# A change to a kernel

A Trainium2 kernel in raw Bass. Each change is traced through the code before it is run; then its result is given, and at the end why.

## The inputs

From the reference program:

~~~python
D_MODEL = 1024
BATCH = 1
SEQ = 1024
DEPTH = 1
DA_HEADS = 4
DA_HEAD_DIM = 64
DA_V_DIM = 2 * DA_HEAD_DIM
DA_QK_WIDTH = DA_HEADS * 2 * DA_HEAD_DIM
DA_WIDTH = DA_HEADS * DA_V_DIM
Q_BLOCK = 128
HB_HEADS = 4
HB_HEAD_DIM = 64
HB_WIDTH = HB_HEADS * HB_HEAD_DIM
MAX_NEG_LOGIT = 80.0
GC_HEADS = 4
GC_KEY_DIM = 32
GC_VAL_DIM = 64
GC_KEY_WIDTH = GC_HEADS * GC_KEY_DIM
GC_WIDTH = GC_HEADS * GC_VAL_DIM
GC_GATE_RANK = 16
GC_GATE_NORMALIZER = 16.0
CHUNK = 64
N_BRANCH = 3
D_FF = 4 * D_MODEL
N_MOD = 6
EPS = 1e-6
IN_SIZES = (DA_QK_WIDTH, DA_QK_WIDTH, DA_WIDTH,
            HB_WIDTH, HB_WIDTH, HB_WIDTH, HB_WIDTH, HB_WIDTH,
            GC_KEY_WIDTH, GC_KEY_WIDTH, GC_WIDTH, GC_WIDTH,
            GC_GATE_RANK, GC_GATE_RANK,
            N_BRANCH * D_MODEL)
D_IN = (2 * DA_QK_WIDTH + DA_WIDTH + 5 * HB_WIDTH + 2 * GC_KEY_WIDTH + 2 * GC_WIDTH
        + 2 * GC_GATE_RANK + N_BRANCH * D_MODEL)
DEPTH_2 = 2
HEAD_DIM = 64
ROPE_THETA = 500000.0
GRID_W = 64
def setup_inputs(seed=0):
    out = dict(first_inputs(seed))
    for name, value in second_inputs(seed + 1).items():
        if name != "x":
            out[name + "_2"] = value
    return out
def setup_inputs(seed=0):
    import zlib
    import numpy as np
    out = dict(_drawn_inputs(seed))
    spreads = {}
    factors = {'diff_subln_g': 4.325,
     'hgrn_norm_g': 4.165,
     'gla_gate_b': 4.848,
     'gla_norm_g': 4.706,
     'norm_mix_2': 2.85,
     'even_gmlp_norm_2': 4.384,
     'even_b_spatial_2': 4.292,
     'odd_cq_norm_2': 8.0,
     'odd_ckv_norm_2': 8.0,
     'odd_dq_norm_2': 8.0,
     'odd_dk_norm_2': 8.0,
     'final_norm_2': 2.837}
    for name, (base, spread) in spreads.items():
        noise = np.random.default_rng([zlib.crc32(name.encode()), seed]).standard_normal(out[name].shape)
        drawn = base * np.exp(spread * noise) if base else spread * noise
        out[name] = __import__('jax').numpy.asarray(drawn.astype(out[name].dtype))
    for name, factor in factors.items():
        out[name] = (out[name] * factor).astype(out[name].dtype)
    return out
~~~

## The kernel

This version passes the check below. Parts that the changes do not touch are left out, as marked.

~~~python
import concourse.bass as bass
from concourse import mybir
from concourse.alu_op_type import AluOpType as ALU
from contextlib import ExitStack
import numpy as np
F32 = mybir.dt.float32
F32R = mybir.dt.float32r
U32 = mybir.dt.uint32
U8 = mybir.dt.uint8
ACT = mybir.ActivationFunctionType
AX = mybir.AxisListType
P = 128
S = 1024
D = 1024
NT = S // P
# ... lines 16 to 19 left out
RING = 4
# ... lines 21 to 26 left out
class Stage:
# ... lines 28 to 35 left out
    def sb(self, name, shape, dt=F32):
        tile = self.ctx.enter_context(self.nc.sbuf_tensor(f"{self.name}_{name}", shape, dt))
        fill_up(self.nc, self.ctx, f"{self.name}_{name}", int(np.prod(shape[1:])) * (1 if dt == U8 else 4))
        return tile
    def ps(self, name, shape):
        return self.ctx.enter_context(self.nc.psum_tensor(f"{self.name}_{name}", shape, F32))
# ... lines 42 to 58 left out
class Ring:
# ... lines 60 to 74 left out
    def wait(self, eng, g, i=0, per=0):
# ... lines 76 to 79 left out
    def feed(self, sp, upto=None):
        upto = min(self.used + RING if upto is None else upto, self.limit - self.shift)
# ... lines 82 to 98 left out
def fill_up(nc, ctx, name, size):
    if size % LINE:
        ctx.enter_context(nc.sbuf_tensor(f"{name}_fill", [P, LINE - size % LINE], U8))
def twin_buffer(nc, ctx, name, shape):
    with nc.sbuf_tensor(f"{name}_r", shape, F32R) as reduced:
        pass
    return ctx.enter_context(nc.sbuf_tensor(name, shape, F32)), reduced
# ... lines 106 to 113 left out
def mod_norm_stage(nc, m):
    with Stage(nc, "mod") as st:
# ... lines 116 to 123 left out
        ss, rs = st.sb("ss", [P, NT]), st.sb("rs", [P, NT])
# ... lines 125 to 263 left out
def group_squares(step, dve, x, tmp, ss):
    step(dve.tensor_tensor(tmp, x, x, ALU.mult))
    step(dve.tensor_reduce(ss, tmp, AX.X, ALU.add))
# ... lines 267 to 274 left out
class Attention:
    def __init__(self, st, units, maps, scale, bias=None):
        self.units, self.maps, self.scale, self.bias = units, maps, scale, bias
        self.n_sc = 2 * maps
        self.S = st.ps("scores", [P, 4, HALF])
# ... lines 280 to 303 left out
    def pe(self, pe, i, queries, keys, values, ident):
        U, M = self.units, self.maps
# ... lines 306 to 330 left out
    def act(self, act, i):
        U, M = self.units, self.maps
# ... lines 333 to 354 left out
    def dve_steps(self):
        U, M = self.units, self.maps
        return U * M * (0 if self.bias is not None else 1) + U * (2 if M == 2 else 0) + U
    def dve(self, dve, i, step, out, bias=None, minus_lam=None):
        U, M = self.units, self.maps
        for u in range(-1, U + 1):
# ... lines 361 to 384 left out
            if u >= 1:
# ... lines 386 to 388 left out
                src = self.O[:, w % 2, 0:dst.shape[-1]]
                if M == 2:
                    step(dve.nop())
                    dve.tensor_copy(dst, src).then_inc(self.out_done, 1)
                else:
                    c = w % 4
                    step(dve.reciprocal(self.ri[:, c:c + 1], self.rs[:, c:c + 1]))
                    dve.tensor_scalar(dst, src, self.ri[:, c:c + 1], None, ALU.mult).then_inc(self.out_done, 1)
LAM_INIT = 0.8 - 0.6
def turn_over(pe, psum, src, ident, done, free, tiles=range(KD)):
# ... lines 399 to 414 left out
def gemm_stage(nc, m, one, one_low, one_high, keys_by_class, table):
    with Stage(nc, "even_gemm") as st:
# ... lines 417 to 426 left out
        A, TP = st.ps("acc", [P, 4, HALF]), st.ps("tp", [P, 2, HALF])
        (par_in, w_cast, first_split, w_split, done, x_in, x_ready, xt_done, y_in, stepped) = (
            st.sem(s_) for s_ in ("par_in", "w_cast", "first_split", "w_split", "done", "x_in", "x_ready", "xt_done", "y_in",
# ... lines 430 to 436 left out
        params = [(cos, m["cos_even"]), (sin, m["sin_even"])]
# ... lines 438 to 440 left out
        tmp = st.sb("tmp", [P, 4, 32])
        block = st.block()
        @block.sync
        def _(sp):
# ... lines 445 to 447 left out
            for t_, src in params:
                sp.dma_start(t_[:], src).then_inc(par_in, 16)
# ... lines 450 to 458 left out
            for n in range(N + 1):
# ... lines 460 to 473 left out
                if n == ONE_IN:
                    for b in range(2):
                        sp.wait_ge(y_stored[b], 16 * len(range(b, NT, 2)))
                    sp.dma_start(one[:, :, :], m["qkT"][0:2, :, :].rearrange("a p n -> p a n")).then_inc(one_in, 16)
# ... lines 478 to 511 left out
        def _(act):
# ... lines 513 to 515 left out
            for n in range(N + 1):
# ... lines 517 to 529 left out
                if n == ONE_CAST:
                    act.wait_ge(one_in, 16)
                    act.activation(class_rows(one_high[:, 0, :]), class_by_class(one[:, 0, :]), ACT.Copy).then_inc(one_cast, 1)
                if n == ONE_CAST + 1:
                    act.activation(one_high[:, 1, :], one[:, 1, :], ACT.Copy).then_inc(one_cast, 1)
# ... lines 535 to 545 left out
        def _(dve):
# ... lines 547 to 556 left out
            dve.wait_ge(par_in, 16 * len(params))
# ... lines 558 to 583 left out
def odd_gemm_stage(nc, m):
    with Stage(nc, "odd_gemm") as st:
        QR, KR, RO = 256, 128, 32
# ... lines 587 to 595 left out
        rows, (tokens, y_high, y_low, gain) = m["oN"], last_rows(m, slots[2])
        row_junk = buf[:, slots[3], NT * LOW - D:NT * LOW]
# ... lines 598 to 600 left out
        keep_rope = m["oN"][:, 7, D - NT * RO:D].rearrange("p (t c) -> p t c", c=RO)
        sq6 = m["oN"][:, 7, 3 * WIDE - D:3 * WIDE - D + NB * P]
        c_high, c_low = m["oN_r"][:, 0:3, :], m["oN_r"][:, 3:6, :]
# ... lines 604 to 610 left out
        A, TP, CT = st.ps("acc", [P, 4, HALF]), st.ps("tp", [P, 2, HALF]), st.ps("ct", [P, 2, HALF])
        TH, R = TP[:, :, :].rearrange("p a (k n) -> p (a k) n", n=P), CT
        summed, added, squared, mean_in, x_root, h_ready, h_turned = (
            st.sem(s_) for s_ in ("summed", "added", "squared", "mean_in", "x_root", "h_ready", "h_turned"))
        x_stored = [st.sem(f"x_stored{t}") for t in range(NT)]
        (par_in, h_cast, h_split, w_cast, w_split, low_done, low_sq, low_ready, ct_done, ct_in, ct_used, done,
         x_in, sq_in, x_ready, xt_done, y_in, root_in, root, lroot_in, lroot, mla_in, mla_cast, stepped) = (
            st.sem(s_) for s_ in ("par_in", "h_cast", "h_split", "w_cast", "w_split", "low_done", "low_sq",
                                  "low_ready", "ct_done", "ct_in", "ct_used", "done", "x_in", "sq_in", "x_ready",
# ... lines 620 to 625 left out
        gq, gk = st.sb("gq", [P, 64]), st.sb("gk", [P, 64])
        gcq, gckv = st.sb("gcq", [P, QR]), st.sb("gckv", [P, KR])
        cos, sin = st.sb("cos", [P, NT * 16]), st.sb("sin", [P, NT * 16])
# ... lines 629 to 635 stand in the diff
            return t_[:, b, 0:KD * widths[s_]]
        def kn(ap):
            return ap.rearrange("p (k n) -> p k n", k=KD)
        @block.sync
        def _(sp):
            def load_w(s_):
                w = buf[:, slots[1 + s_], 0:KD * WIDE].rearrange("p (k n) -> p k n", k=KD)
                for to, g, of in ((slice(0, P), 2 * s_, slice(0, P)), (slice(P, 2 * P), 2 * s_ + 1, slice(0, P)),
# ... lines 644 to 654 stand in the diff
            for t in range(NT):
                sp.wait_ge(x_stored[t], 16)
            sp.wait_ge(low_done, NT)
# ... lines 658 to 678 left out
        def _(pe):
# ... lines 680 to 699 left out
                    ins.then_inc(summed, 1)
            def turn_h(t):
                pe.wait_ge(h_ready, t + 1)
# ... lines 703 to 709 stand in the diff
                    add_rows(t)
                if t == 3:
                    pe.wait_ge(w_split, 1)
# ... lines 713 to 717 left out
            for n in range(N + 1):
                if n < N:
                    s_, t = divmod(n, NT)
                    if t == 0:
                        pe.wait_ge(w_split, s_ + 2)
# ... lines 723 to 730 stand in the diff
                        ins = pe.transpose(CT[:, t // 4, (t % 4) * P:(t % 4 + 1) * P], low[:, t, j * P:(j + 1) * P],
                                           m["ident"][:])
                    ins.then_inc(ct_done, 1)
                if n >= 1:
# ... lines 735 to 738 left out
                    for j in range(NB):
                        ins = pe.transpose(TP[:, i % 2, j * P:(j + 1) * P], x[:, i % 3, j * P:(j + 1) * P],
                                           m["ident"][:])
                    ins.then_inc(xt_done, 1)
        @block.scalar
        def _(act):
            def square(t):
# ... lines 746 to 748 left out
                act.activation(row_junk, rows[:, t, :], ACT.Square, accum_out=ssx[:, t:t + 1]).then_inc(squared, 1)
# ... lines 750 to 752 left out
            def cast_h(t):
                act.wait_ge(h_turned, t + 1)
                act.activation(h_high[:, :, t * P:(t + 1) * P], TH, ACT.Copy).then_inc(h_cast, 1)
# ... lines 756 to 766 left out
            def low_take(t):
# ... lines 768 to 773 left out
                act.activation(junk[:, QR:QR + KR], A[:, t % 4, QR:QR + KR], ACT.Square, accum_out=ssl[:, 1, t:t + 1])\
                   .then_inc(low_sq, 1)
                if t:
# ... lines 777 to 782 stand in the diff
                    take_root(t - 1)
                if t < NT:
                    square(t)
                if t >= 4:
                    low_take(t - 4)
                if t == NT:
# ... lines 789 to 794 stand in the diff
                        act.wait_ge(xt_done, n - 2)
                        act.wait_ge(v_stored[n % 3], 16 * (n // 3))
                    act.wait_ge(done, n + 1)
                    act.activation(x[:, n % 3, :], A[:, (NT + n) % 4, 0:WIDE], ACT.Copy).then_inc(x_in, 1)
                    if n:
                        act.wait_ge(root_in, n)
# ... lines 801 to 809 stand in the diff
                    if i >= 2:
                        act.wait_ge(y_stored[i % 2], 16 * (i // 2))
                    act.activation(y[:, i % 2, :, :], TP[:, i % 2, 0:NB * P].rearrange("p (j n) -> p j n", n=P),
# ... lines 813 to 815 left out
                if n == MLA_AT:
                    act.wait_ge(mla_in, 12 * 16)
                    act.wait_ge(ct_done, 3)
                    act.activation(w_mla_high, w_mla, ACT.Copy).then_inc(mla_cast, 1)
        @block.vector
        def _(dve):
            step = Steps(dve, stepped)
            def add(t):
                dve.wait_ge(m["rows_in"][t], 16)
                for half in range(2):
                    cols = slice(half * HALF, (half + 1) * HALF)
                    dve.wait_ge(summed, 2 * t + half + 1)
                    ins = dve.tensor_tensor(rows[:, t, cols], rows[:, t, cols], R[:, half, :], ALU.add)
                ins.then_inc(added, 1)
            def mean(t):
                dve.wait_ge(squared, t + 1)
                dve.tensor_scalar(ssx[:, t:t + 1], ssx[:, t:t + 1], 1.0 / D, EPS, ALU.mult, ALU.add).then_inc(mean_in, 1)
            def norm(t):
# ... lines 834 to 841 stand in the diff
                dve.tensor_tensor(h_low[:, :, toks], TH, h_high[:, :, toks].bitcast(F32), ALU.subtract).then_inc(h_split, 1)
            def low_w(s_):
                dve.wait_ge(w_cast, s_ + 1)
                dve.tensor_tensor(w_of(buf_r, s_, slots[s_]), w_of(buf, s_, slots[s_]),
                                  w_of(w_high, s_, s_ % 2).bitcast(F32), ALU.subtract).then_inc(w_split, 1)
            def make_tables():
              dve.wait_ge(par_in, 16 * len(params))
              for a in range(2):
                for tables, angle in ((turned_cos, trig[2 * a]), (turned_sin, trig[2 * a + 1])):
                    for table, g in zip(tables, (gq, gk)):
                        cols = slice(32 * a, 32 * a + 32)
                        dve.tensor_tensor(table[:, :, cols].rearrange("p t (b c) -> p t b c", b=2),
                                          angle[:, :].rearrange("p (t c) -> p t c", c=16).unsqueeze(2)
                                          .to_broadcast([P, NT, 2, 16]),
                                          g[:, cols].rearrange("p (b c) -> p b c", b=2).unsqueeze(1)
                                          .to_broadcast([P, NT, 2, 16]), ALU.mult)
# ... lines 858 to 869 left out
            for t in range(NT + 5):
# ... lines 871 to 880 left out
                if t == 2:
                    low_w(0)
                if t == NT + 1:
# ... lines 884 to 895 stand in the diff
                if n:
                    dve.wait_ge(x_ready, n)
                dve.wait_ge(x_in, n + 1)
                v = x[:, n % 3, 0:NB * P].rearrange("p (g c) -> p g c", c=64)
                turned = tmp[:, 0:NB, :].rearrange("p a (g c) -> p (a g) c", c=64)
                s2 = ss[:, n % 2, :]
                for out, tables in ((turned, turned_cos), (v, turned_sin)):
                    for table, of in zip(tables, of_heads):
                        ins = dve.tensor_tensor(out[:, of, :], v[:, of, :],
                                                table[:, t, :].unsqueeze(1).to_broadcast([P, of.stop - of.start, 64]),
                                                ALU.mult)
                step(ins)
                dve.wait_ge(sq_in, n + 1)
                step(dve.tensor_reduce(s2, sq6.rearrange("p (g c) -> p g c", c=64), AX.X, ALU.add))
                dve.tensor_scalar(s2, s2, 1.0 / 64, EPS, ALU.mult, ALU.add).then_inc(root_in, 1)
# ... lines 911 to 920 stand in the diff
                if n == 2:
                    low_w(2)
                if n == MLA_AT:
# ... lines 924 to 928 left out
    for what, of in ((0, 16 + 3 * (pair // 2) + pair % 2), (1, 16 + 3 * (pair // 2) + 2)):
        sp.dma_start(qk[:, pair % 2, what * S:(what + 1) * S], m["qkT"][of, :, :]).then_inc(sem, 16)
def mla_gemm_stage(nc, m, slot, qk, qk_low, qk_high):
    with Stage(nc, "mla_gemm") as st:
        G, W, RO = 4, 96, 32
# ... lines 934 to 936 left out
        c_high, c_low = m["oN_r"][:, 0:3, :], m["oN_r"][:, 3:6, :]
        keep_rope = m["oN"][:, 7, D - NT * RO:D].rearrange("p (t c) -> p t c", c=RO)
        KN, V_AT, NB = G * W, G * W + G * 64, 5
        x = st.sb("x", [P, 3, V_AT + G * 64])
        y, y_rope = st.sb("y", [P, 2, NB, P]), st.sb("y_rope", [RO, P])
        cos, sin = st.sb("cos", [P, NT * 16]), st.sb("sin", [P, NT * 16])
        tmp = st.sb("tmp", [P, 4, G * 16])
        A, TP = st.ps("acc", [P, 4, HALF]), st.ps("tp", [P, 2, 2 * G, P])
        par_in, done, x_in, x_ready, xt_done, y_in, stepped = (
            st.sem(s_) for s_ in ("par_in", "done", "x_in", "x_ready", "xt_done", "y_in", "stepped"))
# ... lines 947 to 951 left out
        def _(sp):
            sp.dma_start(cos[:], m["cos_mla"]).then_inc(par_in, 16)
            sp.dma_start(sin[:], m["sin_mla"]).then_inc(par_in, 16)
# ... lines 955 to 973 left out
        def _(pe):
            for n in range(N + 1):
# ... lines 976 to 985 left out
                if n >= 1:
# ... lines 987 to 995 left out
                    pe.transpose(TP[:, i % 2, 4, :], x[:, i % 3, 2 * P:KN], m["ident"][:]).then_inc(xt_done, 1)
# ... lines 997 to 1019 left out
        def _(dve):
            step = Steps(dve, stepped)
            dve.wait_ge(par_in, 32)
# ... lines 1023 to 1035 left out
def heads_stage(nc, m, qk, qk_low, qk_high):
    with Stage(nc, "heads") as st:
# ... lines 1038 to 1048 left out
        TP = st.ps("turned", [P, 2, 4, P])
# ... lines 1050 to 1095 left out
        def _(pe):
            for n in range(-1, N + 1):
# ... lines 1098 to 1138 left out
                if n >= 1:
# ... lines 1140 to 1142 left out
                    if g >= 2:
                        pe.wait_ge(normed, g - 1)
                    o = (w % 2) * P
                    pe.transpose(OR[:, g % 2, 2 * P + o:3 * P + o],
                                 rib[:, w % 2, :], m["ident"][:]).then_inc(r_done, 1)
# ... lines 1148 to 1160 left out
        def _(act):
# ... lines 1162 to 1170 left out
            for n in range(-1, N + 1):
# ... lines 1172 to 1185 left out
                if 0 <= n < N:
# ... lines 1187 to 1190 left out
                    act.activation(rib[:, n % 2, :].rearrange("p (h c) -> p h c", h=2),
                                   ri[:, c:c + 2].unsqueeze(2).to_broadcast([P, 2, 64]), ACT.Copy).then_inc(wide, 1)
                if n + 1 < N:
                    exp(2 * n + 3)
                if n >= 1 and n % 2 == 0:
                    g = n // 2 - 1
                    act.wait_ge(pv_done, n)
                    if g >= 1:
                        act.wait_ge(normed, g)
# ... lines 1200 to 1244 left out
def even_stage(nc, m, one, one_low, one_high, k_class, table):
    with Stage(nc, "even") as st:
# ... lines 1247 to 1259 left out
        SA, TP = st.ps("scores", [P, 4, HALF]), st.ps("turned", [P, 2, 4, P])
        outs = st.ps("outs", [P, 2, HALF])
        O, OT = outs[:, :, 0:P], outs[:, :, P:2 * P]
# ... lines 1263 to 1449 left out
def merge_stage(nc, m):
    with Stage(nc, "merge") as st:
        KEEP = 2
# ... lines 1453 to 1458 left out
        U = st.ps("up", [P, 4, HALF])
# ... lines 1460 to 1560 left out
def diff_gemm_stage(nc, m, lent, lent_r, first, first_low, first_high, first_table):
    with Stage(nc, "diff_gemm") as st:
        NS, N, KEEP = 5, 3 * NT, 3
# ... lines 1564 to 1572 left out
        A = st.ps("acc", [P, 4, HALF])
        ONE = st.sb("ones", [P, 32])
        rows = st.ps("rows", [P, 2, HALF])
# ... lines 1576 to 1597 left out
        def _(sp):
            src = m["w_diff"].rearrange("h p (k n) -> h p k n", k=KD)
# ... lines 1600 to 1716 left out
def diff_stage(nc, m, lent, lent_r, first, first_low, first_high, first_table):
    with Stage(nc, "diff") as st:
        H, N = 4, 4 * NT
# ... lines 1720 to 1730 left out
        lam, lprod, ss = st.sb("lam", [P, 4]), st.sb("lprod", [P, 2, 64]), st.sb("ss", [P, NT * H])
        junk = st.sb("junk", [P, P])
        SA = st.ps("scores", [P, 4, HALF])
        TP = st.ps("turned", [P, 2, 4, P])
        O = st.ps("outs", [P, 2, HALF])
        (par_in, v_in, high, low, scored, shifted, exped, mixed, t_done, ev, pv_done, normed, squared, root_in, root,
         stepped) = (
            st.sem(x) for x in ("par_in", "v_in", "high", "low", "scored", "shifted", "exped", "mixed", "t_done", "ev",
                                "pv_done", "normed", "squared", "root_in", "root", "stepped"))
# ... lines 1740 to 1919 left out
def out_norm_stage(nc, m, name, src, gain, gate=None, scale=None, shift=None, turned=range(KD), keep=None, layer=None, ahead=None, o_turned_in=None,
                   halves=False):
    with Stage(nc, name) as st:
# ... lines 1923 to 1930 left out
        g = st.sb("gain", [P, D])
        sc, sh, gt = h[:, 1, :], st.sb("shift", [P, D]), st.sb("gate", [P, D])
        ss, rs = st.sb("ss", [P, NT]), st.sb("rs", [P, NT])
        TP, Y, TH = st.ps("tp", [P, 2, KD, P]), st.ps("y_ps", [P, 2, HALF]), st.ps("th", [P, KD, P])
        (par_in, o_turned, o_cast, o_split, w_cast, w_split, done, y_free, added, squared, mean_in, root, h_ready,
         h_turned, h_taken, stepped) = (
            st.sem(s) for s in ("par_in", "o_turned", "o_cast", "o_split", "w_cast", "w_split", "done", "y_free",
                                "added", "squared", "mean_in", "root", "h_ready", "h_turned", "h_taken", "stepped"))
# ... lines 1939 to 2054 left out
        def _(dve):
# ... lines 2056 to 2098 left out
            for t in range(NT + 1):
                if t >= 1:
# ... lines 2101 to 2103 left out
                    dve.tensor_scalar(ss[:, i:i + 1], ss[:, i:i + 1], 1.0 / D, EPS, ALU.mult, ALU.add).then_inc(mean_in, 1)
# ... lines 2105 to 2111 left out
                    ins.then_inc(h_ready, 1)
# ... lines 2113 to 2130 left out
def mlp_stage(nc, m):
    with Stage(nc, "mlp") as st:
# ... lines 2133 to 2142 left out
        ss, rs = st.sb("ss", [P, 2, NT]), st.sb("rs", [P, 2, NT])
# ... lines 2144 to 2148 left out
        Z, Y = st.ps("z", [P, 4, HALF]), st.ps("y_ps", [P, 4, HALF])
        TH = Z[:, :, :].rearrange("p (b a) n -> p b (a n)", b=2).rearrange("p b (k n) -> p b k n", n=P)
        x_in, w_cast, first_split, w_split, z_done, z_free, r_free, u_in, y_done, y_free, stepped, added, stored = (
            st.sem(s) for s in ("x_in", "w_cast", "first_split", "w_split", "z_done", "z_free", "r_free", "u_in", "y_done",
                                "y_free", "stepped", "added", "stored"))
        gains_in, squared, mean_in, root, x1_ready, h_ready, h_turned, h_cast, h_taken = (
            st.sem(s) for s in ("gains_in", "squared", "mean_in", "root", "x1_ready", "h_ready", "h_turned", "h_cast",
# ... lines 2156 to 2159 left out
        def _(sp):
            sp.dma_start(x[:], m["x1"].rearrange("(t p) d -> p t d", p=P)).then_inc(x_in, 16)
            sp.dma_start(gt[:], m["mod"][0:1, 5 * D:6 * D].to_broadcast([P, D])).then_inc(x_in, 16)
# ... lines 2163 to 2178 left out
        def _(pe):
            def hidden(i):
                pe.wait_ge(w_split, i * 2 + 1)
                for n in range(NZ):
                    f, th = n // 2, n % 2
                    if n >= 4:
                        pe.wait_ge(z_free, i * NZ + (n - 3))
# ... lines 2186 to 2205 left out
            def turn_h(t):
                pe.wait_ge(h_ready, t + 1)
                if t >= 2:
                    pe.wait_ge(h_taken, t - 1)
                else:
                    pe.wait_ge(z_free, TURNS * NZ)
                for k in range(KD):
                    ins = pe.transpose(TH[:, t % 2, k, :], h[:, t % 2, k * P:(k + 1) * P], m["ident"][:])
                ins.then_inc(h_turned, 1)
# ... lines 2215 to 2229 left out
        def _(act):
# ... lines 2231 to 2233 left out
            with act.Fori(0, TURNS) as i:
                for n in range(NZ):
                    act.wait_ge(z_done, i * NZ + (n + 1))
                    act.wait_ge(r_free, i * NZ + (n + 1))
                    act.activation(r[:, n % 2, :], Z[:, n % 4, :], ACT.Relu).then_inc(z_free, 1)
            def squares(t, which):
# ... lines 2240 to 2246 left out
                act.activation(junk, x[:, t, :], ACT.Square, accum_out=ss[:, which, t:t + 1]).then_inc(squared, 1)
            def take_root(t, which):
                of = (slice(None), which, slice(t, t + 1))
                act.wait_ge(mean_in, 2 * t + which + 1)
                act.activation(rs[of], ss[of], ACT.Sqrt).then_inc(root, 1)
            def cast_h(t):
                act.wait_ge(h_turned, t + 1)
                act.activation(next_high[:, :, t * P:(t + 1) * P], TH[:, t % 2, :, :], ACT.Copy).then_inc(h_cast, 1)
# ... lines 2255 to 2267 left out
        def _(dve):
# ... lines 2269 to 2276 left out
            def hidden(i):
                for n in range(NZ):
                    f, th = n // 2, n % 2
                    dve.wait_ge(z_free, i * NZ + (n + 1))
# ... lines 2281 to 2294 left out
            def mean(t, which):
                of = (slice(None), which, slice(t, t + 1))
                dve.wait_ge(squared, 2 * t + which + 1)
                dve.tensor_scalar(ss[of], ss[of], 1.0 / D, EPS, ALU.mult, ALU.add).then_inc(mean_in, 1)
# ... lines 2299 to 2319 left out
            for t in range(NT + 3):
# ... lines 2321 to 2324 left out
                if 2 <= t < NT + 2:
                    inverse(t - 2, 1)
                    if t >= 4:
                        dve.wait_ge(h_turned, t - 3)
                    dve.scalar_tensor_tensor(h[:, t % 2, :], x[:, t - 2, :], rs[:, 1, t - 2:t - 1], g_even,
                                             ALU.mult, ALU.mult).then_inc(h_ready, 1)
# ... lines 2331 to 2340 left out
def spatial_stage(nc, m):
    with Stage(nc, "spatial") as st:
        G, C, W2 = 4, 64, 256
# ... lines 2344 to 2350 left out
        sq = st.sb("sq", [P, NT, W2])
        ss = st.sb("ss", [P, NT, G])
        gn, ws, bs = st.sb("gn", [P, W2]), st.sb("ws", [P, G * P]), st.sb("bs", [P, G])
        Z = st.ps("z_ps", [P, 4, HALF])
        M = st.ps("mixed", [P, 2, HALF])
        par_in, w_cast, w_split, z_done, z_free, root_in, root, v_ready, mixed, gated, stepped = (
            st.sem(s) for s in ("par_in", "w_cast", "w_split", "z_done", "z_free", "root_in", "root", "v_ready", "mixed", "gated",
# ... lines 2358 to 2360 left out
        def _(sp):
            for t, src in ((gn, m["even_gmlp_norm_2"]), (ws, m["w_spatial"]), (bs, m["b_spatial"])):
                sp.dma_start(t[:], src).then_inc(par_in, 16)
# ... lines 2364 to 2368 left out
        def _(pe):
            w = [t_.rearrange("p (k n) -> p k n", k=KD) for t_ in (w_high[:, :], buf_r[:, slot, :])]
            for t in range(NT):
                if t >= 4:
                    pe.wait_ge(z_free, t - 3)
                for k in range(KD):
                    if t == 0 and k % 2 == 0:
                        pe.wait_ge(w_split, k // 2 + 1)
# ... lines 2377 to 2384 stand in the diff
                pe.matmul(M[:, g % 2, :].rearrange("p (t c) -> p t c", c=C), ws[:, g * P:(g + 1) * P], v,
                          start=True, stop=True).then_inc(mixed, 1)
        @block.scalar
        def _(act):
# ... lines 2389 to 2391 left out
            for t in range(NT):
                act.wait_ge(z_done, t + 1)
                act.activation(z[:, t, :], Z[:, t % 4, :], ACT.Gelu_apprx_tanh).then_inc(z_free, 1)
            m["ring"].release(act)
            act.wait_ge(root_in, 1)
            act.activation(ss[:, :, :], ss[:, :, :], ACT.Sqrt).then_inc(root, 1)
        @block.vector
        def _(dve):
            step = Steps(dve, stepped)
            for j in range(4):
                dve.wait_ge(w_cast, j + 1)
# ... lines 2403 to 2417 stand in the diff
                dve.scalar_tensor_tensor(m["oN"][:, :, 768 + g * C:768 + (g + 1) * C],
                                         M[:, g % 2, :].rearrange("p (t c) -> p t c", c=C), bs[:, g:g + 1], u,
                                         ALU.add, ALU.mult).then_inc(gated, 1)
def scans_stage(nc, m, lent, lent_r):
    MAX_NEG_LOGIT = 80.0
    with Stage(nc, "scans") as st:
        NC, LEVELS, KEEP = S // P, 8, 3
# ... lines 2425 to 2438 left out
        E = st.sb("E", [P, 2, S])
# ... lines 2440 to 2442 left out
        ss = st.sb("ss", [P, NT, 4])
        masks = st.sb("masks", [P, LEVELS, P], U8)
        restart = st.sb("restart", [P, S], U8)
        own = (st.sb("own32", [P, 256]), st.sb("own64", [P, P]))
        gn = (st.sb("gn_gla", [P, 64]), st.sb("gn_hgrn", [P, 64]))
# ... lines 2448 to 2451 left out
        A, B, G = st.ps("A", [P, 4, HALF]), st.ps("B", [P, 2, HALF]), st.ps("G", [P, 2, HALF])
# ... lines 2453 to 2455 left out
        (par_in, t_done, t_in, n_done, n_in, gate_mm, mags, logs, neg_k, keys, spans, spans_e, kend, kt_turned, kn_in,
# ... lines 2457 to 2469 left out
        params = [(E[:, 0, :], m["levels"]), (E[:, 1, :], m["restart"]), (own[0][:], m["own32"]),
# ... lines 2471 to 2519 left out
        def upto(us):
            return sum(1 for e in ends if e <= us + 1e-6)
        def turn_start(u):
            return sum(PRO[:u]) + sum(KV[:u]) + sum(LEVELS * (MID[x] + LEV[x]) for x in range(u))
        def point(u, what, lv=0):
            us = turn_start(u)
            if what == "pro":
                return us + PRO[u]
            if what == "kv":
                return us + PRO[u] + KV[u]
            return us + PRO[u] + KV[u] + (lv + 1) * (MID[u] + LEV[u])
# ... lines 2531 to 2537 left out
        def _(sp):
# ... lines 2539 to 2546 left out
            for t, src in params:
                sp.dma_start(t, src).then_inc(par_in, 16)
# ... lines 2549 to 2553 left out
            def load(j):
# ... lines 2555 to 2559 left out
                if what == "gate":
                    branch, q = divmod(x, 4)
                    src = slots(14 + branch + 4 * (q // 2), KD, HALF)[:, :, (q % 2) * n:(q % 2 + 1) * n]
                else:
                    src = m["w_hgrn"][x - 1, :, :].rearrange("p (k n) -> p k n", k=KD)[:, :, cols[0] * P:cols[0] * P + n]
                sp.dma_start(to, src).then_inc(turn_in if j == 1 else w_in[(j - 1) % 2], 16)
# ... lines 2566 to 2596 left out
        def _(pe):
# ... lines 2598 to 2640 left out
            pe.wait_ge(par_in, 16 * len(params))
# ... lines 2642 to 2654 left out
            for u in range(3):
# ... lines 2656 to 2688 left out
                for lv in range(LEVELS):
                    pe.wait_ge(kq_ready, u * LEVELS + lv + 1)
# ... lines 2691 to 2715 left out
        def _(act):
            step = Steps(act, acted)
            taken = [0]
            def drain(to):
                while taken[0] < min(to, len(TILES)):
# ... lines 2721 to 2728 left out
                    else:
# ... lines 2730 to 2733 left out
                        width, src = (HALF, G[:, b % 2, :]) if what == "gate" else (256, G[:, b % 2, 256:512])
# ... lines 2735 to 2778 left out
            for u in range(3):
# ... lines 2780 to 2786 left out
                if not gla:
# ... lines 2788 to 2792 left out
                    act.activation(ss[:, :, 0:HEADS[u - 1]], ss[:, :, 0:HEADS[u - 1]], ACT.Sqrt).then_inc(root, 1)
# ... lines 2794 to 2826 left out
                drain(upto(point(u, "kv")))
                for lv in range(1, LEVELS):
                    for d in range(2):
                        act.wait_ge(x_ready, 2 * (u * (LEVELS - 1) + lv - 1) + d + 1)
                        act.activation(E[:, d, :], E[:, d, :], ACT.Exp).then_inc(x_exp, 1)
                    drain(upto(point(u, "lv", lv - 1)))
# ... lines 2833 to 2841 left out
                drain(upto(point(u, "lv", LEVELS - 1)))
            act.wait_ge(root_in, 3)
            act.activation(ss[:, :, 0:2], ss[:, :, 0:2], ACT.Sqrt).then_inc(root, 1)
            drain(len(TILES))
        @block.vector
        def _(dve):
# ... lines 2848 to 2865 left out
            dve.wait_ge(par_in, 16 * len(params))
# ... lines 2867 to 2876 left out
            def lower(to):
                while lowered[0] < min(to, len(TILES)):
                    for later in split_after(lowered[0]):
                        high, low, raw = region(later)
                        dve.wait_ge(w_cast, later)
                        dve.tensor_tensor(low, raw, high.bitcast(F32), ALU.subtract).then_inc(w_split, 1)
                    lowered[0] += 1
            for u in range(3):
# ... lines 2885 to 2941 left out
                for d in range(2):
# ... lines 2943 to 2953 left out
                    else:
                        src, dst_ = (slice(0, NC - 1), slice(1, NC)) if d == 0 else (slice(1, NC), slice(0, NC - 1))
# ... lines 2956 to 2997 left out
                def select(lv, pair):
                    for h in range(2 * pair, 2 * pair + 2):
                        n = LEV0[u] + lv * H + h
                        dve.wait_ge(lev_done, n + 1)
                        src = A[:, 2 * (h % 2):2 * (h % 2) + 2, :].rearrange("p a (c n) -> p (a c) n", n=P)
                        to = AT[:, :, h * P:(h + 1) * P]
                        dve.memset(wait_taker[:], 0.0)
                        if lv == 0:
                            dve.tensor_copy(to, src).then_inc(sel_done, 1)
                        else:
                            dve.copy_predicated(to, masks[:, lv, :].unsqueeze(1).to_broadcast([P, NC, P]), src)\
                               .then_inc(sel_done, 1)
                        dve.wait_ge(sel_done, n + 1)
                for lv in range(1, LEVELS):
                    exponents(lv, 0)
                    if not gla:
                        exponents(lv, 1)
                    if lv >= 2:
                        lower(upto(point(u, "lv", lv - 2)))
                    select(lv - 1, 0)
                    if gla:
                        exponents(lv, 1)
                        select(lv - 1, 1)
                    e = 2 * (u * (LEVELS - 1) + lv - 1)
                    dve.wait_ge(x_exp, e + 1)
                    size = 1 << lv
# ... lines 3024 to 3031 left out
                    dve.wait_ge(kq_ready, u * LEVELS + lv + 1)
                lower(upto(point(u, "lv", LEVELS - 2)))
                for pair in range(H // 2):
                    select(LEVELS - 1, pair)
                if gla:
                    dve.wait_ge(intra_done, 1)
                    dve.tensor_tensor(dst[:, 0:4, :], dst[:, 0:4, :], quarter(B[:, :, :]), ALU.add)
# ... lines 3039 to 3044 stand in the diff
                sq = KQ[:, :, :].rearrange("p a n -> p (a n)")[:, flat].rearrange("p (t v) -> p t v", v=W)
                cg = c[:, :, :].rearrange("p a n -> p (a n)")[:, flat].rearrange("p (t v) -> p t v", v=W)
                sqg = sq.rearrange("p t (g c) -> p t g c", c=64)
                s2 = ss[:, :, 0:H]
                step(dve.tensor_tensor(sq, dst, dst, ALU.mult))
# ... lines 3050 to 3052 left out
                step(dve.tensor_tensor(sq, dst, cg, ALU.mult))
                if u < 2:
                    lower(max(last_of("T", u + 1), upto(turn_start(u + 1)) + DRAINED[u + 1][0]))
                dve.wait_ge(root, u + 1)
                step(dve.reciprocal(s2, s2))
                step(dve.tensor_tensor(sqg, sqg, s2.unsqueeze(3).to_broadcast([P, NT, H, 64]), ALU.mult))
                dve.tensor_tensor(dst.rearrange("p t (g c) -> p t g c", c=64), sqg,
                                  gn[0 if gla else 1][:, :].unsqueeze(1).unsqueeze(1).to_broadcast([P, NT, H, 64]),
                                  ALU.mult).then_inc(out_done, 1)
                dve.wait_ge(out_done, u + 1)
            lower(len(TILES))
            dve.wait_ge(values_cast, 1)
            dve.tensor_tensor(buf_r[:, 0, :], buf[:, 0, :], lent_r[:, 0, :].bitcast(F32), ALU.subtract)
def last_rows(m, slot):
    of, of_r = m["ring"].buf[:, slot, :], m["ring"].buf_r[:, slot, :]
    return of_r[:, 0:S], of_r[:, S:S + D], of_r[:, S + D:S + 2 * D], of[:, S + 2 * D:S + 3 * D]
def moe_stage(nc, m, layer, keep_last, out=None):
    with Stage(nc, f"moe{layer}") as st:
# ... lines 3071 to 3082 left out
        gates, rows = st.sb("gates", [P, NE]), st.sb("rows", [P, NE], U32)
# ... lines 3084 to 3093 left out
        TP, AP_ = st.ps("xt_ps", [P, 4, P]), st.ps("at_ps", [P, 4, P])
        G, U, Y = st.ps("g_ps", [P, 2, HALF]), st.ps("u_ps", [P, 2, HALF]), st.ps("y_ps", [P, 2, HALF])
# ... lines 3096 to 3109 left out
        if keep_last:
            tokens, y_high, y_low, gain = last_rows(m, (first + 3 * NE - 2) % RING)
# ... lines 3112 to 3124 left out
        def _(sp):
            if keep_last:
                sp.dma_start(token_ids[:], m["alibi"][0, 0:1, 896:896 + S].to_broadcast([P, S])).then_inc(ids_in, 16)
            m["ring"].feed(sp)
            if keep_last:
                sp.wait_ge(y_done, 2 * LAST)
                sp.dma_start(gain, m["norm_mix_2_1"]).then_inc(m["gain_in"], 16)
# ... lines 3132 to 3148 left out
        def _(pool):
# ... lines 3150 to 3176 left out
            if out is not None:
                pool.wait_ge(xt_in, 2 * NE + 1)
                take_wait(NE + LAST)
                pool.indirect_dma_start(xs[:, 0, :], None, m["x1"],
                                        bass.IndirectOffsetOnAxis(ap=rows[:, LAST:NE], axis=0)).then_inc(last_in, 16)
# ... lines 3182 to 3265 left out
        def _(act):
# ... lines 3267 to 3297 left out
            def gate(i, j):
# ... lines 3299 to 3301 left out
                act.activation(sg[:, j % 2, :], G[:, j % 2, :], ACT.Silu).then_inc(sg_in, 1)
# ... lines 3303 to 3467 left out
def build_program(nc, m, out):
    with ExitStack() as ctx:
# ... lines 3470 to 3474 left out
        m["gates"] = nc.dram_tensor("branch_gates", (3 * KD, P, S), F32, kind="Internal").ap()
        m["h"] = nc.dram_tensor("h_rows", (S, D), F32, kind="Internal").ap()
        m["ident_dram"], m["ident"] = m["ident"], ctx.enter_context(nc.sbuf_tensor("identity", [P, P], F32))
        m["wr"] = ctx.enter_context(nc.sbuf_tensor("wr", [P, KD, 16], F32))
        m["cact"] = ctx.enter_context(nc.sbuf_tensor("cact", [P, KD], F32))
        ctx.enter_context(nc.sbuf_tensor("to_the_line", [P, BANK - FIRST_BYTE % BANK - 4 * (P + 16 * KD + KD)], U8))
# ... lines 3481 to 3495 left out
        with ExitStack() as both:
# ... lines 3497 to 3500 left out
            one, one_low = twin_buffer(nc, both, "diff_first", [P, 2, S])
# ... lines 3502 to 3511 left out
        with ExitStack() as both:
            one, one_low, one_high = (both.enter_context(nc.sbuf_tensor(f"even_one{n_}", [P, 2, S], dt))
# ... lines 3514 to 3662 left out
~~~

## The check

Each version is built for the chip and then run in the instruction-level simulator with its race detector on. The run must end, and the outputs must be finite and agree with the reference within bounds. A version can fail by a data race, a semaphore race, a deadlock, NaN or inf, wrong values, a read of memory that it has not written, or a refusal by the build. The simulator fills memory that was never written with NaN and refuses most reads of bytes that still belong to an earlier tile.

## Change 1, to the kernel above

~~~diff
--- before.py
+++ after.py
@@ -629,7 +629,8 @@
         params = list(zip(trig, (m["cos_row"], m["sin_row"], m["cos_col"], m["sin_col"])))
         params += [(gq, m["odd_dq_norm_2"]), (gk, m["odd_dk_norm_2"]), (gcq, m["odd_cq_norm_2"]),
                    (gckv, m["odd_ckv_norm_2"]), (cos, m["cos_mla"]), (sin, m["sin_mla"])]
-        tmp = st.sb("tmp", [P, 4, P])
+        normed = st.sb("normed", [P, 2, D])
+        tmp = normed[:, 0, 0:4 * P].rearrange("p (a n) -> p a n", n=P)
         ss, ssl = st.sb("ss", [P, 2, HEADS]), st.sb("ssl", [P, 2, NT])
         block = st.block()
         def w_of(t_, s_, b):
@@ -644,11 +645,12 @@
                                   (slice(2 * P, WIDE), 2 * s_, slice(P, WIDE - P))):
                     sp.dma_start(w[:, :, to], m["w_gqa"][g, :, :].rearrange("p (k n) -> p k n", k=KD)[:, :, of])\
                       .then_inc(w_in[s_], 16)
-            for t_, src in params:
-                sp.dma_start(t_[:], src).then_inc(par_in, 16)
             for t in range(NT):
                 sp.wait_ge(added, t + 1)
                 sp.dma_start(m["x1"][t * P:(t + 1) * P, :], rows[:, t, :]).then_inc(x_stored[t], 16)
+                if t == 0:
+                    for t_, src in params:
+                        sp.dma_start(t_[:], src).then_inc(par_in, 16)
             load_w(0)
             sp.wait_ge(h_ready, NT)
             load_w(1)
@@ -703,7 +705,7 @@
                 if t >= 1:
                     pe.wait_ge(h_split, t)
                 for k in range(KD):
-                    ins = pe.transpose(TH[:, k, :], rows[:, t, k * P:(k + 1) * P], m["ident"][:])
+                    ins = pe.transpose(TH[:, k, :], normed[:, t % 2, k * P:(k + 1) * P], m["ident"][:])
                 ins.then_inc(h_turned, 1)
             for t in range(NT + 3):
                 if t < NT:
@@ -723,8 +725,8 @@
                     tile(NT + n, 1 + s_, t).then_inc(done, 1)
                 if n == 4:
                     pe.wait_ge(low_ready, NT)
-                if 4 <= n < 7:
-                    j = n - 4
+                if n in (4, 6, 8):
+                    j = (n - 4) // 2
                     if j:
                         pe.wait_ge(ct_used, j)
                     for t in range(NT):
@@ -777,6 +779,8 @@
                     low_root(t - 1)
             cast_w(0)
             for t in range(NT + 4):
+                if t == 4:
+                    act.wait_ge(x_stored[0], 16)
                 if 2 <= t < NT + 2:
                     cast_h(t - 2)
                 if 1 <= t <= NT:
@@ -789,6 +793,8 @@
                     cast_w(1)
             m["ring"].release(act)
             low_root(NT - 1)
+            for t in range(NT):
+                act.wait_ge(x_stored[t], 16)
             for n in range(N + 1):
                 if n < N:
                     if n >= 3:
@@ -801,9 +807,10 @@
                     act.activation(sq6, A[:, (NT + n) % 4, 0:NB * P], ACT.Square).then_inc(sq_in, 1)
                     act.wait_ge(root_in, n + 1)
                     act.activation(ss[:, n % 2, :], ss[:, n % 2, :], ACT.Sqrt).then_inc(root, 1)
-                if 4 <= n < 7:
-                    act.wait_ge(ct_done, n - 3)
-                    act.activation(c_high[:, n - 4, :], CT[:, :, :].rearrange("p a n -> p (a n)"), ACT.Copy).then_inc(ct_in, 1)
+                if n in (4, 6, 8):
+                    j = (n - 4) // 2
+                    act.wait_ge(ct_done, j + 1)
+                    act.activation(c_high[:, j, :], CT[:, :, :].rearrange("p a n -> p (a n)"), ACT.Copy).then_inc(ct_in, 1)
                 if n >= 1:
                     i = n - 1
                     act.wait_ge(xt_done, i + 1)
@@ -834,8 +841,9 @@
                 one = ssx[:, t:t + 1]
                 dve.wait_ge(x_root, t + 1)
                 step(dve.reciprocal(one, one))
-                dve.wait_ge(x_stored[t], 16)
-                dve.scalar_tensor_tensor(rows[:, t, :], rows[:, t, :], one, gain[:], ALU.mult, ALU.mult).then_inc(h_ready, 1)
+                if t >= 2:
+                    dve.wait_ge(h_turned, t - 1)
+                dve.scalar_tensor_tensor(normed[:, t % 2, :], rows[:, t, :], one, gain[:], ALU.mult, ALU.mult).then_inc(h_ready, 1)
             def low_h(t):
                 toks = slice(t * P, (t + 1) * P)
                 dve.wait_ge(h_cast, t + 1)
@@ -884,12 +892,15 @@
                     low_w(1)
                 if t == NT + 2:
                     make_tables()
+                if t == 5:
+                    dve.wait_ge(par_in, 16 * len(params))
                 if t >= 5:
                     low_norm(t - 5)
             c3, s3 = (v[:, :].rearrange("p (t c) -> p t c", c=16) for v in (cos, sin))
             o = QR + KR
             rope(step, dve, low[:, :, o:o + 16], low[:, :, o + 16:o + 32], c3, s3,
                  [tmp[:, j, :].rearrange("p (t c) -> p t c", c=16) for j in range(4)])
+            dve.wait_ge(x_stored[NT - 1], 16)
             step(dve.tensor_copy(keep_rope, low[:, :, o:o + 32]))
             for n in range(N):
                 s_, t = divmod(n, NT)
@@ -911,10 +922,11 @@
                 t5, v5 = (u.rearrange("p g (a b c) -> p g a b c", a=2, b=2) for u in (turned, v))
                 dve.tensor_tensor(t5[:, :, :, 0, :], t5[:, :, :, 0, :], v5[:, :, :, 1, :], ALU.subtract)
                 step(dve.tensor_tensor(t5[:, :, :, 1, :], t5[:, :, :, 1, :], v5[:, :, :, 0, :], ALU.add))
-                if 4 < n <= 7:
-                    dve.wait_ge(ct_in, n - 4)
-                    dve.tensor_tensor(c_low[:, n - 5, :], CT[:, :, :].rearrange("p a n -> p (a n)"),
-                                      c_high[:, n - 5, :].bitcast(F32), ALU.subtract).then_inc(ct_used, 1)
+                if n in (5, 7, 9):
+                    j = (n - 5) // 2
+                    dve.wait_ge(ct_in, j + 1)
+                    dve.tensor_tensor(c_low[:, j, :], CT[:, :, :].rearrange("p a n -> p (a n)"),
+                                      c_high[:, j, :].bitcast(F32), ALU.subtract).then_inc(ct_used, 1)
                 dve.wait_ge(root, n + 1)
                 step(dve.reciprocal(s2, s2))
                 dve.tensor_tensor(v, turned, s2.unsqueeze(2).to_broadcast([P, HEADS, 64]), ALU.mult).then_inc(x_ready, 1)
@@ -2377,8 +2389,8 @@
                     ins = three_passes(pe, Z[:, t % 4, :], [h[:, k, t * P:(t + 1) * P] for h in (h_high, h_low)],
                                        [v[:, k, :] for v in w], k == 0, k == KD - 1)
                 ins.then_inc(z_done, 1)
-            pe.wait_ge(v_ready, 1)
             for g in range(G):
+                pe.wait_ge(v_ready, g + 1)
                 if g >= 2:
                     pe.wait_ge(gated, g - 1)
                 v = z[:, :, W2 + g * C:W2 + (g + 1) * C]
@@ -2403,15 +2415,17 @@
                 dve.tensor_tensor(quarter(buf_r[:, slot, :], j), quarter(buf[:, slot, :], j),
                                   quarter(w_high, j).bitcast(F32), ALU.subtract).then_inc(w_split, 1)
             dve.wait_ge(par_in, 48)
-            dve.wait_ge(z_free, NT)
             v = z[:, :, W2:2 * W2].rearrange("p t (g c) -> p t g c", c=C)
-            group_squares(step, dve, v, sq[:, :, :].rearrange("p t (g c) -> p t g c", c=C), ss[:, :, :])
+            for t in range(NT):
+                dve.wait_ge(z_free, t + 1)
+                group_squares(step, dve, v[:, t, :, :], sq[:, t, :].rearrange("p (g c) -> p g c", c=C), ss[:, t, :])
+                dve.tensor_tensor(z[:, t, W2:2 * W2], z[:, t, W2:2 * W2], gn[:, :], ALU.mult)
             dve.tensor_scalar(ss[:, :, :], ss[:, :, :], 1.0 / C, EPS, ALU.mult, ALU.add).then_inc(root_in, 1)
             dve.wait_ge(root, 1)
             step(dve.reciprocal(ss[:, :, :], ss[:, :, :]))
-            step(dve.tensor_tensor(v, v, ss[:, :, :].unsqueeze(3).to_broadcast([P, NT, G, C]), ALU.mult))
-            dve.tensor_tensor(z[:, :, W2:2 * W2], z[:, :, W2:2 * W2],
-                              gn[:, :].unsqueeze(1).to_broadcast([P, NT, W2]), ALU.mult).then_inc(v_ready, 1)
+            for g in range(G):
+                dve.tensor_tensor(v[:, :, g, :], v[:, :, g, :], ss[:, :, g:g + 1].to_broadcast([P, NT, C]), ALU.mult)\
+                   .then_inc(v_ready, 1)
             for g in range(G):
                 dve.wait_ge(mixed, g + 1)
                 u = z[:, :, g * C:(g + 1) * C]
@@ -3039,6 +3053,8 @@
                     dve.wait_ge(intra_done, 2)
                     step(dve.tensor_tensor(dst[:, 4:8, :], dst[:, 4:8, :], quarter(A[:, 0:2, :]), ALU.add))
                 else:
+                    if u == 2:
+                        lower(upto(point(u, "lv", LEVELS - 1)))
                     dve.wait_ge(intra_done, 2 + u)
                     step(dve.tensor_tensor(dst, dst, B8[:, :, :], ALU.add))
                 flat = slice(0, NT * W)
~~~

### Trace

1. The hunks in order:
   - (a) Odd stage: `tmp` [P,4,P] gives way to `normed` [P,2,D], and `tmp` becomes a view of its slot 0.
   - (b) SP issues the parameter loads after the store of row 0.
   - (c) PE `turn_h` transposes `normed[:, t % 2]` instead of `rows`.
   - (d) PE's CT turns move from n = 4, 5, 6 to n = 4, 6, 8.
   - (e) ACT waits `x_stored[0]` at t == 4, then all `x_stored` before the N loop.
   - (f) ACT's CT copies move to n = 4, 6, 8.
   - (g) `norm` writes `normed`, and waits `h_turned` instead of `x_stored[t]`.
   - (h) DVE waits `par_in` at t == 5, and `x_stored[NT - 1]` before `keep_rope`.
   - (i) DVE's CT subtractions move to n = 5, 7, 9.
   - (j) Spatial stage: `v_ready` is counted per group; squares and the gain are applied per tile.
   - (k) Scans stage: an added `lower` for u == 2.

2. Hunk (a): `normed` takes 2*1024*4 = 8192 bytes per partition where `tmp` took 4*128*4 = 2048, a growth of 6144. The allocation total cannot be formed from the printed lines. The view covers floats 0..511 of slot 0, so `tmp[:, 0:NB, :]` and `tmp[:, j, :]` keep their shapes.

3. Does `norm` overwrite a slot that PE still reads? At t=0 and 1 the slots are fresh. At t=2 the wait is `h_turned` >= 1, so tile 0's transposes are complete. At t=7 it is `h_turned` >= 6, so tile 5 has left slot 1. PE reads only after `pe.wait_ge(h_ready, t + 1)`. Both directions are ordered.

4. Can that wait deadlock? `norm(t)` first waits `x_root` t+1. ACT issues `take_root(t)` in its trip t+1, after `cast_h(t-1)`, which waits `h_turned` >= t. Thus `x_root` t+1 already follows a larger `h_turned` count than the new wait asks for, and the wait adds no cycle.

5. Does the rope's `tmp` meet live rows in slot 0? The last slot-0 tile is t=6. Before the rope, `low_h(7)` waits `h_cast` 8, and that cast waits `h_turned` 8, so PE has finished. Slot 0's writes are earlier on DVE and were completed before PE took them. The body of `low_norm` is left out, so whether it touches `tmp` is not settled by the print.

6. Hunk (b): who reads the parameters early? `make_tables` waits `par_in` itself at t = NT+2. The new wait at t == 5 stands before `low_norm(0)`, and the rope comes later still. SP issues the loads after `added` >= 1, which DVE's `add(0)` gives long before its trip 5, so no cycle forms. The total stays `16 * len(params)`, so the wait means that all have landed, as the Trainium skill's DMA page demands.

7. Removing `x_stored[t]` from `norm` removes a guard for everything that later overwrote `rows`. `norm` itself now only reads `rows[:, t, :]`, as the store does, so those two do not conflict. The later writers need their own cover:
   - `c_high` is rows 0..2, written by ACT from n=4, after its loop over all eight `x_stored`.
   - `sq6` lies in row 7, also ACT, after the same loop.
   - `c_low` is rows 3..5, written by DVE after `ct_in`, which ACT raises after that loop.
   - `keep_rope` is in row 7, written by DVE after `x_stored[NT - 1]`.
   - `x` is written by ACT in the N loop, wherever it lies, after all stores.

8. What of `low_take(0)` at ACT t = 4, which writes `junk`? Its definition is left out. The new wait on `x_stored[0]` covers row 0's store. Row 0's reader `norm(0)` is covered because `cast_h(0)` at trip 2 waited `h_turned` 1, which follows `h_ready` 1. The placement of `junk` beyond row 0 cannot be read; nothing printed contradicts row 0.

9. Does ACT's wait on all `x_stored` deadlock? SP stores row t on `added` t+1. All adds come early in DVE's first loop, which ACT has already served by then. The stores precede `load_w(0)` on SP, so they do not wait on it.

10. CT turns, first trip: PE n=4 (j=0) raises `ct_done` 1. ACT n=4 waits 1 and raises `ct_in` 1. DVE n=5 waits 1 and raises `ct_used` 1. Middle: PE n=6 waits `ct_used` 1; ACT n=6 waits `ct_done` 2; DVE n=7 raises `ct_used` 2. Last: PE n=8 waits 2; ACT n=8 waits `ct_done` 3; DVE n=9 raises 3. Every index is 0, 1, 2 on all three engines.

11. Could PE n=6 stall ACT in a ring? It issues tile 6's `done` before its CT part. DVE n=5 needs `x_in` 6, `sq_in` 6 and `x_ready` 5, none of which needs PE's n=6 CT turn. At n=8, `ct_used` 2 needs DVE n=7, which needs ACT's n=7 copy of tile 7, issued before PE's n=8. The CT banks are rewritten only after both readers, and ACT's and DVE's reads are separated by `ct_in`.

12. ACT at `MLA_AT` waits `ct_done` 3, now raised at PE n=8 instead of n=6. `MLA_AT` is left out. At 7 the chain still moves: `ct_used` 2 needs only ACT's n=7 work before that block. At 6 it would cycle, since DVE n=7 needs ACT n=7. At 8 or more it is harmless. The printed lines do not fix the value.

13. Hunk (j): for each t DVE waits `z_free` t+1, squares `v[:, t]` through `step`, reduces to `ss[:, t, :]` [P,4], then multiplies `z[:, t, 256:512]` by `gn`. The squares are taken before the gain and completed by `step`, so the mean is of the unscaled values. ACT writes other tiles meanwhile.

14. Are the gain writes visible to the final multiply? The root handshake and `step(dve.reciprocal(...))` stand between, on a strict FIFO queue as the Trainium skill describes, so the last gain multiply is complete. Scaling then commutes with the old order. The broadcast [P,8,1] to [P,8,64] is legal.

15. `v_ready` now rises four times. PE waits g+1 and reads only group g's 64 columns, while DVE writes group g+1's. The columns are disjoint, and no single-increment wait remains in the printed PE lines.

16. Hunk (k): does `lower(upto(point(2, "lv", 7)))` wait on something ACT does only after DVE moves? ACT calls `drain` with the same limit before `act.wait_ge(root_in, 3)`. PE's level work needs `sel_done`, which DVE has already given in `select(LEVELS - 1, pair)`. The closing `lower(len(TILES))` resumes from `lowered[0]`, so each split is still made once. The schedule behind `split_after` is left out.

17. Forecast: the riskiest new access is the reuse of oN rows once `norm` no longer waits for the stores. It is closed by ACT's loop `act.wait_ge(x_stored[t], 16)` and by `ct_in` for DVE. Residual doubt sits in `MLA_AT`, `low_norm` and space. No printed line leads to a failure, so a pass is expected.

Verdict before the run: it passes the check (chance of passing: 82 in 100).

### Result

The version passed the check. It also gave the right result on a Trainium2 chip.

## Why change 1 passed

A near version failed with a data race:

~~~text
RaceCondition: Single-core race (core 0)
READ(odd_gemm_gcq) without proper synchronization with prior op WRITE(odd_gemm_gcq) that updates odd_gemm_par_in to 112, but this READ only waited on odd_gemm_par_in >= 0 since its last clear or decrement (352 increments before that are not counted). The prior op is SDMA packets on HWDGE queue of SP (qSPDynamicHW) engines 0,1,2,3,4,5,6,7,8,9,10,11,12,13,14,15 (#462 on engine 0).
[cut]
~~~

From that version to this one:

~~~diff
--- before.py
+++ after.py
@@ -893,4 +893,6 @@
                 if t == NT + 2:
                     make_tables()
+                if t == 5:
+                    dve.wait_ge(par_in, 16 * len(params))
                 if t >= 5:
                     low_norm(t - 5)
~~~

The place most easily broken is the move of the parameter loads behind the store of row 0, together with the removal of `dve.wait_ge(x_stored[t], 16)` from `norm`. `gcq` is the seventh entry of `params`, so its load brings `par_in` to 7 × 16 = 112, the message's figure. Without the new lines the first printed DVE wait on `par_in` is in `make_tables`, at t = NT + 2 = 10, while `low_norm(0)` to `low_norm(4)` run at t = 5 to 9. The reader is likely `low_norm`, whose body is left out; the message names only `gcq`, and a read that had waited for `par_in` >= 0.

`dve.wait_ge(par_in, 16 * len(params))` at t == 5 waits for all 10 loads, 160, before the first `low_norm`. The deciding rule is the skill's: a DMA's data has landed only when its full increment has arrived.

In the old kernel the loads stood before the row stores on SP, and `norm` waited `x_stored[t]`. By the skill, a semaphore increment lands after every earlier write of that SDMA engine, so this likely covered `gcq`. The change reverses that order for row 0 and drops the wait.

The trace in hindsight. The forecast was right. Step 6 decided it: it set the t == 5 wait before `low_norm(0)`, with `make_tables` waiting only at NT + 2 and the count at `16 * len(params)`, which is 160 for ten loads. The trace's last step ranked the reuse of the oN rows as riskiest, while the near run failed at `par_in`. Steps 5, 8, 12 and 16 rested on left-out lines: `low_norm`, `junk`, `MLA_AT`, and `split_after` with PE's level work. Space was also open. The simulator pass settles these doubts for the check: no cycle, no overlap reported, and the space sufficed.

To carry over. When a change moves parameter loads later on a DMA queue, or removes a wait on another DMA of that queue, check for each loaded buffer that its first reader still has a wait, its own or one that it follows, that covers the full count of the loads' semaphore.
